# A change to a kernel

A Trainium2 kernel in raw Bass for eight cores. Each change is traced through the code before it is run; then its result is given, and at the end why.

## The inputs

From the reference program:

~~~python
D_MODEL = 2048
BATCH = 4
SEQ = 2048
DEPTH = 1
DEC_BATCH = 4
DEC_SEQ = 8192
N_MEM = 256
D_MIX = D_MODEL
EPS = 1e-6
SSD_WIDTH = D_MIX // 2
SSD_HEAD_DIM = 64
SSD_HEADS = SSD_WIDTH // SSD_HEAD_DIM
SSD_GROUPS = 2
SSD_STATE = 128
SSD_CHUNK = 128
D_CONV = 5
CONV_CH = SSD_WIDTH + 2 * SSD_GROUPS * SSD_STATE
DT_MIN = 1e-3
DT_MAX = 1e-1
ATT_WIDTH = D_MIX // 4
ATT_HEAD_DIM = 64
ATT_HEADS = ATT_WIDTH // ATT_HEAD_DIM
ATT_KV_HEADS = 2
WINDOW = 128
BLOCK = 128
MEM_WIDTH = D_MIX - SSD_WIDTH - ATT_WIDTH
MEM_HEADS = 4
MEM_HEAD_DIM = MEM_WIDTH // MEM_HEADS
IN_SIZES = (CONV_CH, SSD_WIDTH, 2 * SSD_HEADS,
            ATT_HEADS * ATT_HEAD_DIM, ATT_KV_HEADS * ATT_HEAD_DIM, ATT_KV_HEADS * ATT_HEAD_DIM, ATT_WIDTH,
            MEM_WIDTH, MEM_WIDTH)
D_IN = sum(IN_SIZES)
def setup_inputs(seed: int = 0) -> dict:
    key = jax.random.key(seed)
    ks = jax.random.split(key, 24)
    f32 = jnp.float32
    def nrm(k, shape, scale):
        return jax.random.normal(k, shape, f32) * scale
    u = jax.random.uniform(ks[8], (DEPTH, 2, SSD_HEADS), f32)
    dt0 = jnp.exp(u * (math.log(DT_MAX) - math.log(DT_MIN)) + math.log(DT_MIN))
    return {
        'x_prompt': nrm(ks[0], (BATCH, SEQ, D_MODEL), 1.0),
        'x_sample': nrm(ks[1], (DEC_BATCH, DEC_SEQ, D_MODEL), 1.0),
        'mem_prompt': nrm(ks[2], (BATCH, N_MEM, D_MODEL), 1.0),
        'mem_sample': nrm(ks[3], (DEC_BATCH, N_MEM, D_MODEL), 1.0),
        'norm_g': 1.0 + nrm(ks[4], (DEPTH, D_MODEL), 0.02),
        'w_in': nrm(ks[5], (DEPTH, D_MODEL, D_IN), D_MODEL ** -0.5),
        'conv_w': nrm(ks[6], (DEPTH, D_CONV, CONV_CH), D_CONV ** -0.5),
        'conv_b': nrm(ks[7], (DEPTH, CONV_CH), 0.02),
        'dt_bias': dt0 + jnp.log(-jnp.expm1(-dt0)),
        'a_log': jnp.log(jax.random.uniform(ks[9], (DEPTH, 2, SSD_HEADS), f32, minval=1.0, maxval=16.0)),
        'd_skip': 1.0 + nrm(ks[10], (DEPTH, SSD_HEADS), 0.02),
        'ssd_norm_g': 1.0 + nrm(ks[11], (DEPTH, SSD_WIDTH), 0.02),
        'q_norm_g': 1.0 + nrm(ks[12], (DEPTH, ATT_HEAD_DIM), 0.02),
        'k_norm_g': 1.0 + nrm(ks[13], (DEPTH, ATT_HEAD_DIM), 0.02),
        'sink': nrm(ks[14], (DEPTH, ATT_HEADS), 0.5),
        'mem_norm_g': 1.0 + nrm(ks[15], (DEPTH, D_MODEL), 0.02),
        'w_mem_kv': nrm(ks[16], (DEPTH, D_MODEL, 2 * MEM_WIDTH), D_MODEL ** -0.5),
        'mq_norm_g': 1.0 + nrm(ks[17], (DEPTH, MEM_HEAD_DIM), 0.02),
        'mk_norm_g': 1.0 + nrm(ks[18], (DEPTH, MEM_HEAD_DIM), 0.02),
        'w_out': nrm(ks[19], (DEPTH, D_MIX, D_MODEL), D_MIX ** -0.5),
    }
~~~

## The kernel

This version passes the check below. Parts that the changes do not touch are left out, as marked.

~~~python
import numpy as np
from contextlib import ExitStack
import concourse.bass as bass
import concourse.mybir as mybir
from concourse.bass_utils import run_bass_kernel_spmd
F32 = mybir.dt.float32
BF16 = mybir.dt.bfloat16
AF = mybir.ActivationFunctionType
ALU = mybir.AluOpType
AX = mybir.AxisListType
D = 2048
KC = 16
NMEM = 256
EPS = 1e-6
XF, XB, XW, XS, BT, BC, SB, REC = 0, 1024, 2048, 3072, 4096, 4352, 4864, 5888
HALF_TOK, HALF_OUT, HALF_MEM, HALVES = 0, 13, 21, 25
# ... lines 17 to 27 left out
class Sig:
# ... lines 29 to 38 left out
    def at(self, *event):
        if self.counting:
            return self.sem, self.value.get(event, 0)
        return self.sem, self.value[event]
    def all(self):
        return self.sem, max(self.value.values(), default=0)
# ... lines 45 to 57 left out
    def matmul(self, *a, **k):
        return self
# ... lines 60 to 63 left out
    def tensor_tensor(self, *a, **k):
        return self
# ... lines 66 to 69 left out
    def tensor_copy(self, *a, **k):
        return self
# ... lines 72 to 77 left out
    def memset(self, *a, **k):
        return self
    def dma_start(self, *a, **k):
        return self
    def wait_ge(self, *a, **k):
        return self
    def then_inc(self, *a, **k):
        return self
def build_program(segs):
# ... lines 87 to 92 left out
    def din(name, shape, dt=F32):
        return nc.dram_tensor(name, list(shape), dt, kind="ExternalInput").ap()
    xs = [din(f"x{i}", [T, D]) for i, (T, H) in enumerate(segs)]
# ... lines 96 to 104 left out
    dtb_d = din("dtb", [1, 32])
    alog_d = din("alog", [1, 32])
    dskip_d = din("dskip", [1, 16])
    gq_d = din("gq", [1, 64])
    gk_d = din("gk", [1, 64])
    sink_d = din("sink", [1, 8])
    gmq_d = din("gmq", [1, 128])
    gmk_d = din("gmk", [1, 128])
    cmat_d = din("cmat", [128, 5, 128])
    alibi_d = din("alibi", [128, 6, 512])
    ys = [nc.dram_tensor(f"y{i}", [H, D], F32, kind="ExternalOutput").ap() for i, (T, H) in enumerate(segs)]
    wb = nc.dram_tensor("wb", [HALVES, 128, 4096], BF16, kind="Internal").ap()
# ... lines 117 to 119 left out
    with ExitStack() as es:
        def sb(name, shape, dt, stack=es):
            return stack.enter_context(nc.sbuf_tensor(name, list(shape), dt))
# ... lines 123 to 125 left out
        def sig(name, by=1):
            s = Sig(es.enter_context(nc.semaphore(name)), by)
            sigs.append(s)
            return s
        def bank(name):
            s = Bank(es.enter_context(nc.semaphore(name)))
            sigs.append(s)
            return s
        cmat_b = sb("cmat_b", [128, 5, 128], BF16)
        dtb_bc = sb("dtb_bc", [128, 32], F32)
# ... lines 136 to 144 stand in the diff
        rstdx = sb("rstdx", [128, 2], F32)
        with ExitStack() as sweep_a:
            cmat_f = sb("cmat_f", [128, 3, 128], F32, sweep_a)
            wf = sb("wf", [128, 12, KC, 128], BF16, sweep_a)
            hnT = sb("hnT", [128, 8, KC, 128], BF16, sweep_a)
            xin = sb("xin", [128, 2, D], F32, sweep_a)
            u = sb("u", [128, 15, 516], BF16, sweep_a)
            Dw = sb("Dw", [128, 12, 5, 128], BF16, sweep_a)
            cv = sb("cv", [128, 2, 12, 512], BF16, sweep_a)
            rec_a = sb("rec_a", [128, 2, 4352], BF16, sweep_a)
            xtok = sb("xtok", [128, 1024], BF16, sweep_a)
            xw = sb("xw", [128, 1024], BF16, sweep_a)
            Sa = sb("Sa", [128, 1024], F32, sweep_a)
# ... lines 158 to 170 stand in the diff
            gs = sb("gs", [128, KC], F32, sweep_a)
            gm = sb("gm", [128, KC], F32, sweep_a)
            convw = sb("convw_s", [128, 12, 5], F32, sweep_a)
            convb = sb("convb_s", [128, 12], F32, sweep_a)
        wring = sb("wring", [128, 4, 4096], BF16)
        hnB = sb("hnB", [128, 4, KC, 128], BF16)
        zs = sb("zs", [128, 6, D], BF16)
        hnL = sb("hnL", [128, KC, 128], BF16)
        qT = sb("qT", [128, 8, 512], BF16)
# ... lines 180 to 185 left out
        X = sb("X", [128, 2, 16, 128], BF16)
        E = sb("E", [128, 16, 128], BF16)
        PT = sb("PT", [128, 2, 3, 512], BF16)
        PmT = sb("PmT", [128, 2, 512], BF16)
        CBm = sb("CBm", [128, 2, 2, 128], BF16)
        yo = sb("yo", [128, 512], F32)
        yg = sb("yg", [128, 1024], F32)
        oall = sb("oall", [128, D], BF16)
        S = sb("S", [128, 1024], F32)
        Sbf = sb("Sbf", [128, 1024], BF16)
        res = sb("res", [128, 4, 512], F32)
        mkT = sb("mkT", [128, 2, 4, NMEM], BF16)
        mvaug = sb("mvaug", [128, 2, 2, 4, 129], BF16)
        alibi_b = sb("alibi_b", [128, 6, 512], BF16)
        sq = sb("sq", [128, 512], F32)
        qn = sb("qn", [128, 2, 512], BF16)
        kt = sb("kt", [128, 128], F32)
        ssn = sb("ssn", [128, 2, 8], F32)
        rstdn = sb("rstdn", [128, 2, 8], F32)
        den = sb("den", [128, 4, 4], F32)
        ss2 = sb("ss2", [128, 2], F32)
        rs2 = sb("rs2", [128, 2], F32)
        psA = [ps(f"psA{i}", [128, 512], F32) for i in range(4)]
        psT = ps("psT", [128, 2048], BF16)
        psY = ps("psY", [128, 1024], F32)
        pv = psT[:].rearrange("p (k n) -> p k n", n=128)
        identb = cmat_b[:, 0, :]
        Tf_f, Tb_f = cmat_f[:, 1, :], cmat_f[:, 2, :]
        Tf_b, Tb_b = cmat_b[:, 1, :], cmat_b[:, 2, :]
        Lf_b, Lb_b = cmat_b[:, 3, :], cmat_b[:, 4, :]
        def bc(ap, shape, axis):
            return ap.unsqueeze(axis).broadcast_to(list(shape))
        def heads64(ap):
            return ap.rearrange("p (h d) -> p h d", d=64)
        A = [bank(f"A{i}_empty") for i in range(4)]
        T = [bank(f"T{i}_empty") for i in range(2)]
        Y = [bank(f"Y{i}_empty") for i in range(2)]
        d_const = sig("d_const", 16)
# ... lines 224 to 230 stand in the diff
        d_dt = [sig(f"d_dt{i}", 16) for i in range(3)]
        d_sb = sig("d_sb", 16)
        d_alibi = sig("d_alibi", 16)
        d_xm = [sig(f"d_xm{i}", 16) for i in range(2)]
        d_w = [sig(f"d_w{i}", 16) for i in range(4)]
        d_hn = [sig(f"d_hn{i}", 16) for i in range(5)]
        d_ck = [sig(f"d_ck{i}", 16) for i in range(2)]
        d_res = [sig(f"d_res{i}", 16) for i in range(4)]
        d_y = [sig(f"d_y{i}", 16) for i in range(4)]
        p_hnT = sig("p_hnT")
        p_feat = sig("p_feat")
        p_conv = sig("p_conv")
        p_dt = sig("p_dt")
        p_cum = sig("p_cum")
# ... lines 245 to 268 left out
        v_par = sig("v_par")
        v_wf = sig("v_wf")
        v_Dw = sig("v_Dw")
# ... lines 272 to 287 left out
        g_par = sig("g_par")
# ... lines 289 to 319 left out
        conv_no = {k: n for n, k in enumerate(sorted(conv_at, key=lambda k: (conv_at[k], feat_no[k])))}
# ... lines 321 to 339 left out
        for (si_, ch_), n_ in chunk_no.items():
            if 0 < ch_ <= own[si_]:
                d_sb_before[n_], before_ = before_, n_
# ... lines 343 to 358 left out
        ob_of = {k: n for n, k in enumerate(CH)}
# ... lines 360 to 403 left out
        for t_ in range(len(BTL)):
            slots_ = dense_of(t_)
            keys_ = blocks_b(t_)
            for c_ in range(4):
# ... lines 408 to 412 left out
                for i_, units_ in enumerate(mine_):
# ... lines 414 to 438 left out
        for g_, key_ in enumerate(group_key):
# ... lines 440 to 444 left out
        for ob_, (si_, ch_) in enumerate(CH):
            kbs_ = keys_of(si_, ch_)
            uses_ = [("cb",)] + [("s", 0, kb) for kb in kbs_[:2]] + [("s", 0, kb) for kb in kbs_[2:]] + [("s", 1, kb) for kb in kbs_]
            uses_ += [("seg", hq) for hq in range(4)] + [("pv", 0), ("pv", 1), ("ms", 0), ("ms", 1), ("mpv", 0), ("mpv", 1)]
            uses_ += [("y", 0), ("off", 0, 0), ("off", 0, 1), ("y", 1), ("off", 1, 0), ("off", 1, 1), ("st", 0), ("st", 1)]
            for use_ in uses_:
                acc_of[(ob_,) + use_] = turn % 4
                turn += 1
        def wait_sweep_a(e):
            e.wait_ge(*p_sta.all())
            e.wait_ge(*a_Sa.all())
# ... lines 456 to 463 stand in the diff
                si, b = norm_of[n]
                if n >= 2:
                    e.wait_ge(*a_hn.at(n - 2))
                e.dma_start(out=xin[:, n % 2, :], in_=xs[si][b * 128:(b + 1) * 128, :]).then_inc(*d_x[n % 2](n))
        def sp_wf(e, cb):
            if cb >= 2:
                e.wait_ge(*v_wf.at(cb - 2))
            e.dma_start(out=wf_stage(cb), in_=w_feat[cb]).then_inc(*d_wf[cb % 2](cb))
        def wf_stage(cb):
# ... lines 473 to 480 left out
        def sp_bg_in(e, q):
            if q < n_quarters:
                if q >= 2:
                    e.wait_ge(*v_bg.at(q - 2))
                e.dma_start(out=bg_in[:, q % 2, :], in_=w_big[q // 4, :, q % 4 * 1024:(q % 4 + 1) * 1024]).then_inc(*d_bgin[q % 2](q))
        def sp_setup(e):
            sp_x(e, 0)
            e.dma_start(out=gn[:], in_=g_norm).then_inc(*d_const("gn"))
            e.dma_start(out=cmat_f[:], in_=cmat_d[:, 0:3, :]).then_inc(*d_const("cmat"))
            e.dma_start(out=bg_in[:, 1, 0:256].rearrange("p (a n) -> p a n", n=128), in_=cmat_d[:, 3:5, :]).then_inc(*d_const("strict"))
            sp_wf(e, 0)
            sp_x(e, 1)
            e.wait_ge(*g_par.at("gs"))
            e.dma_start(out=gs[:, 0:8], in_=g_ssd).then_inc(*d_const("gs"))
            e.dma_start(out=gm[:], in_=g_mem).then_inc(*d_const("gm"))
# ... lines 496 to 504 stand in the diff
            sp_x(e, 3)
            for cb in range(3, 12):
                sp_wf(e, cb)
                if cb in (4, 6):
                    sp_x(e, cb // 2 + 2)
            e.wait_ge(*v_par.at("wdt"))
            sp_bg_in(e, 0)
            sp_bg_in(e, 1)
        def sp_hn(e, n):
            si, b = norm_of[n]
            if b <= own[si]:
                e.wait_ge(*T[0].at("hn", n))
                e.wait_ge(*T[1].at("hn", n))
                e.dma_start(out=hn_st[kv_no(si, b)], in_=hnT[:, norm_slot(n)]).then_inc(*d_hnst[norm_slot(n)](n))
        def sp_chunk(e, kind, si, ch):
            n = chunk_no[si, ch]
            if kind == "tr" and ch < own[si]:
                ob, c, p = ob_of[si, ch], ch % 4, AT.index((si, ch // 4))
                e.wait_ge(*A[2 + conv_no[si, ch // 4, 11] % 2].at("cv", si, ch // 4, 11))
                e.dma_start(out=ck_st[ob, :, BC:SB].rearrange("p (b n) -> p b n", n=128),
                            in_=cv[:, p % 2, 8:12, c * 128:(c + 1) * 128]).then_inc(*d_bc[p % 2](n))
                e.wait_ge(*v_dt.at("wgt", p))
                e.dma_start(out=dt_st[ob], in_=dq[:, p % 3, c, 0:3, :].rearrange("p f h -> p (f h)")).then_inc(*d_dt[p % 3](n))
                e.wait_ge(*v_rec.at(n))
                e.wait_ge(*T[1].at("bt", n))
                e.dma_start(out=ck_st[ob, :, 0:BC], in_=rec_a[:, n % 2, :]).then_inc(*d_rec[n % 2](n))
            if kind == "st" and ch <= own[si]:
                e.wait_ge(*a_Sa.at(n))
                e.dma_start(out=ck_st[ob_of[si, ch - 1], :, SB:REC], in_=Sa_bf[:]).then_inc(*d_sb(n))
        def sp_sweep_a(e):
            sp_setup(e)
            for j in range(n_slots):
                p, si, ti, cb = slot_a(j)
                if j < n_feat and p + 1 < len(AT):
                    if cb in (0, 2, 4, 6):
                        sp_x(e, 4 * p + 6 + cb // 2)
                    if cb in (1, 3, 5, 7):
                        sp_hn(e, 4 * p + 4 + cb // 2)
                for step in chunk_steps.get(j - 1, []):
# ... lines 544 to 550 stand in the diff
        def pe_norm(e, n):
            e.wait_ge(*a_hn.at(n))
            for h in range(2):
                e.wait_ge(*T[h].free_for("hn", n))
                for k in range(8 * h, 8 * h + 8):
                    ins = e.transpose(out=pv[:, k, :], in_=hn[:, k * 128:(k + 1) * 128], identity=identb)
                ins.then_inc(*p_hnT(n, h))
        def pe_feat(e, j):
            p, si, ti, cb = slot_a(j)
# ... lines 560 to 568 left out
            for k in range(KC):
                ins = e.matmul(psA[j % 2][:, 0:n * 128].rearrange("p (s n) -> p s n", n=128), lhsT=wf[:, cb, k, :], rhs=hnT[:, s0:s0 + n, k, :],
                               start=k == 0, stop=k == KC - 1)
            ins.then_inc(*p_feat(j))
        def pe_conv(e, si, ti, cb):
            j, n = feat_no[si, ti, cb], conv_no[si, ti, cb]
            if n == 0:
                e.wait_ge(*v_Dw.at())
# ... lines 577 to 579 left out
            for k in range(5):
                ins = e.matmul(psA[2 + n % 2][:], lhsT=Dw[:, cb, k, :], rhs=u[:, j % 15, k:k + 512], start=k == 0, stop=k == 4)
            ins.then_inc(*p_conv(si, ti, cb))
        def pe_dt(e, p):
            e.wait_ge(*Y[1].free_for("dt", p))
            if p == 0:
                e.wait_ge(*v_par.at("wdt"))
            pd = psY[:, 512:640].rearrange("p (c n) -> p c n", n=32)
            for i in range(4):
# ... lines 589 to 602 stand in the diff
                e.wait_ge(*A[2 + conv_no[si, ch // 4, 9] % 2].at("cv", si, ch // 4, 9))
                for h, cbs, use in ((0, range(8), "x"), (1, range(8, 10), "bt")):
                    e.wait_ge(*T[h].free_for(use, n))
                    for cb in cbs:
                        ins = e.transpose(out=psT[:, cb * 128:(cb + 1) * 128], in_=cv[:, p % 2, cb, c * 128:(c + 1) * 128], identity=identb)
                    ins.then_inc(*p_ctr(n, h))
            else:
                e.wait_ge(*v_xw.at(n))
                e.wait_ge(*T[1].at("bt", n))
                for g in range(2):
                    e.wait_ge(*Y[g].free_for("S", n))
                    e.matmul(psY[:, g * 512:(g + 1) * 512], lhsT=rec_a[:, n % 2, BT + g * 128:BT + (g + 1) * 128],
# ... lines 615 to 621 stand in the diff
                p, si, ti, cb = slot_a(j)
                if j < n_feat:
                    pe_feat(e, j)
                for key in convs_of.get(j, []):
                    pe_conv(e, *key)
                if j < n_feat and p + 1 < len(AT) and cb in (1, 3, 5, 7):
                    pe_norm(e, 4 * p + 4 + cb // 2)
                if cb == 7 and p < len(AT) and p or cb == 1 and p == len(AT):
                    pe_cum(e, p - 1)
# ... lines 631 to 648 left out
        def hn_slot_free(e, n):
            if n >= 8 and norm_of[n - 8][1] <= own[norm_of[n - 8][0]]:
                e.wait_ge(*d_hnst[norm_slot(n)].at(n - 8))
# ... lines 652 to 662 left out
        def act_conv(e, si, ti, cb):
            n, p = conv_no[si, ti, cb], AT.index((si, ti))
            e.wait_ge(*p_conv.at(si, ti, cb))
            if cb == 8 and p >= 2 and stored(p - 2):
                e.wait_ge(*d_bc[p % 2].at(last_chunk(p - 2)))
# ... lines 668 to 674 left out
        def dq_free(e, p):
            if p >= 3:
                n = last_chunk(p - 3)
                e.wait_ge(*(v_rec if stored(p - 3) else v_xw).at(n))
                e.wait_ge(*Y[1].at("S", n if chunk_of[n][1] else n - 1))
                if stored(p - 3):
                    e.wait_ge(*d_dt[p % 3].at(n))
        def act_exps(e, p):
            if p < len(AT):
                e.wait_ge(*Y[1].at("dt", p))
# ... lines 685 to 687 left out
                e.activation(out=dq[:, p % 3, :, 3, :], in_=dtmp[:], func=AF.Ln, bias=1.0).then_inc(*a_dt("dtv", p))
            if p:
                q = p - 1
                e.wait_ge(*Y[1].at("cum", q))
                e.activation(out=dq[:, q % 3, :, 1, :], in_=cum[:], func=AF.Exp)
                e.activation(out=dq[:, q % 3, :, 2, :], in_=tot[:], func=AF.Exp)
                e.wait_ge(*v_dt.at("sub", q))
                e.activation(out=dend[:], in_=dend[:], func=AF.Exp).then_inc(*a_dt("end", q))
        def act_chunk_a(e, kind, si, ch):
            n = chunk_no[si, ch]
            if kind == "tr":
                e.wait_ge(*p_ctr.at(n, 1))
                if n >= 2:
                    if chunk_of[n - 2][1]:
                        e.wait_ge(*p_sta.at(n - 2, 1))
                    if chunk_of[n - 2][1] < own[chunk_of[n - 2][0]]:
                        e.wait_ge(*d_rec[n % 2].at(n - 2))
                else:
                    e.wait_ge(*v_wf.all())
                e.activation(out=rec_a[:, n % 2, BT:BC], in_=psT[:, 1024:1280], func=AF.Copy).then_inc(*T[1]("bt", n))
            elif ch <= own[si]:
                e.wait_ge(*Y[1].at("S", n))
                if d_sb_before.get(n) is not None:
                    e.wait_ge(*d_sb.at(d_sb_before[n]))
                e.activation(out=Sa_bf[:], in_=Sa[:], func=AF.Copy).then_inc(*a_Sa(n))
        def act_sweep_a(e):
            e.wait_ge(*d_const.all())
            e.activation(out=A_bc[:], in_=A_bc[:], func=AF.Exp).then_inc(*a_par("A"))
            e.activation(out=esink[:], in_=esink[:], func=AF.Exp).then_inc(*a_par("sink"))
# ... lines 717 to 741 left out
        def dve_wf(e, cb):
            e.wait_ge(*d_wf[cb % 2].at(cb))
            e.tensor_tensor(out=wf[:, cb], in0=wf_stage(cb), in1=bc(gn[:], [128, KC, 128], 2), op=ALU.mult).then_inc(*v_wf(cb))
        def dve_Dw(e, cb):
            for k in range(5):
                ins = e.tensor_scalar_mul(out=Dw[:, cb, k, :], in0=cmat_f[:, 0, :], scalar1=convw[:, cb, k:k + 1])
            if cb == 11:
                ins.then_inc(*v_Dw())
        def dve_dt(e, p):
            e.wait_ge(*p_dt.at(p))
            if p:
                e.wait_ge(*a_dt.at("dtv", p - 1))
            e.tensor_tensor(out=dtmp[:], in0=psY[:, 512:640].rearrange("p (c n) -> p c n", n=32), in1=bc(dtb_bc[:], [128, 4, 32], 1),
                            op=ALU.add).then_inc(*Y[1]("dt", p))
        def dve_cum(e, p):
            e.wait_ge(*p_cum.at(p))
# ... lines 758 to 767 stand in the diff
            if p < len(AT):
                e.wait_ge(*a_dt.at("dtv", p))
                e.tensor_tensor(out=dq[:, p % 3, :, 0, :], in0=dq[:, p % 3, :, 3, :], in1=bc(A_bc[:], [128, 4, 32], 1), op=ALU.mult).then_inc(*v_dt("a4", p))
            if p:
                e.wait_ge(*a_dt.at("end", p - 1))
                e.tensor_tensor(out=dq[:, (p - 1) % 3, :, 4, :], in0=dq[:, (p - 1) % 3, :, 3, :], in1=dend[:], op=ALU.mult).then_inc(*v_dt("wgt", p - 1))
# ... lines 774 to 783 stand in the diff
            if kind == "tr":
                e.wait_ge(*p_ctr.at(n, 0))
                if n:
                    e.wait_ge(*(v_rec.at(n - 1) if chunk_of[n - 1][1] < own[chunk_of[n - 1][0]] else v_xw.at(n - 1)))
                e.tensor_copy(out=xtok[:], in_=psT[:, 0:1024]).then_inc(*T[0]("x", n))
                e.wait_ge(*T[0].at("x", n))
                e.wait_ge(*v_dt.at("wgt", p))
                def scaled(out, by):
                    return e.tensor_tensor(out=heads64(out), in0=heads64(xtok[:]), in1=bc(by, [128, 16, 64], 2), op=ALU.mult)
                if ch:
                    if n:
                        e.wait_ge(*p_sta.at(n - 1 if chunk_of[n - 1][1] else n - 2, 1))
                    scaled(xw[:], dq[:, p % 3, c, 4, 16:32]).then_inc(*v_xw(n))
                if ch < own[si]:
                    if n >= 2 and chunk_of[n - 2][1] < own[chunk_of[n - 2][0]]:
                        e.wait_ge(*d_rec[n % 2].at(n - 2))
                    scaled(rec_a[:, n % 2, XF:XB], dq[:, p % 3, c, 3, 0:16])
                    scaled(rec_a[:, n % 2, XB:XW], dq[:, p % 3, c, 3, 16:32])
                    scaled(rec_a[:, n % 2, XW:XS], dq[:, p % 3, c, 4, 0:16])
                    scaled(rec_a[:, n % 2, XS:BT], dskip_bc[:]).then_inc(*v_rec(n))
            else:
                opening = ch == segs[si][0] // 128 - 1
                if n:
# ... lines 807 to 809 left out
                    e.wait_ge(*Y[1].at("S", before))
                if not opening:
                    e.wait_ge(*a_dt.at("end", p))
                    e.tensor_tensor(out=heads64(Sa[:]), in0=heads64(Sa[:]), in1=bc(dq[:, p % 3, c, 2, 16:32], [128, 16, 64], 2), op=ALU.mult).then_inc(*v_Sa("mul", n))
                    e.wait_ge(*v_Sa.at("mul", n))
                for g in range(2):
                    gs_ = slice(g * 512, (g + 1) * 512)
                    e.wait_ge(*p_sta.at(n, g))
                    if opening:
                        e.tensor_copy(out=Sa[:, gs_], in_=psY[:, gs_]).then_inc(*Y[g]("S", n))
                    else:
                        e.tensor_tensor(out=Sa[:, gs_], in0=Sa[:, gs_], in1=psY[:, gs_], op=ALU.add).then_inc(*Y[g]("S", n))
        def dve_sweep_a(e):
            e.wait_ge(*d_const.all())
            e.tensor_copy(out=cmat_b[:, 0:3, :], in_=cmat_f[:])
            e.tensor_copy(out=cmat_b[:, 3:5, :], in_=bg_in[:, 1, 0:256].rearrange("p (a n) -> p a n", n=128)).then_inc(*v_par("cmat"))
            e.tensor_tensor(out=wdt[:], in0=wdt_f, in1=bc(gn[:], [128, KC, 32], 2), op=ALU.mult).then_inc(*v_par("wdt"))
            for n in range(4):
                dve_wf(e, n)
                dve_norm_out(e, n)
# ... lines 830 to 837 stand in the diff
                if p == 0 and cb < 8:
                    dve_wf(e, cb + 4)
                if j < 12:
                    dve_Dw(e, j)
                if j < n_feat and p + 1 < len(AT) and cb in (1, 3, 5, 7):
                    dve_norm_out(e, 4 * p + 4 + cb // 2)
                if cb == 0 and p:
                    dve_dts(e, p - 1)
                if cb == 7 and p < len(AT) and p or cb == 1 and p == len(AT):
# ... lines 847 to 855 left out
        def pool_norm(e, n):
# ... lines 857 to 860 left out
            e.tensor_scalar(out=r, in0=ssx[:, n % 2:n % 2 + 1], scalar1=1.0 / D, scalar2=EPS, op0=ALU.mult, op1=ALU.add).then_inc(*g_rx("mean", n))
            e.wait_ge(*g_rx.at("mean", n))
            e.tensor_tensor(out=r, in0=r, in1=mhalf[:, 0:1], op=ALU.pow).then_inc(*g_rx(n))
        def pool_u(e, j):
# ... lines 865 to 867 left out
            if not halo_only(si, ti, cb):
                if first(si, ti):
                    e.memset(here[:, 514:516], 0.0).then_inc(*g_u("right", si, ti, cb))
                else:
                    e.tensor_copy(out=here[:, 514:516], in_=u[:, feat_no[si, ti + 1, cb] % 15, 2:4]).then_inc(*g_u("right", si, ti, cb))
            if not first(si, ti) and (si, ti + 1, cb) in conv_no:
                above = u[:, feat_no[si, ti + 1, cb] % 15]
                e.tensor_copy(out=above[:, 0:2], in_=here[:, 512:514]).then_inc(*g_u("left", si, ti + 1, cb))
            if ti == 0:
# ... lines 877 to 889 stand in the diff
                    pool_u(e, j)
        def unit_psum(u):
            b = unit_no[u] % 2
            return Y[b], psY[:, b * 512:(b + 1) * 512]
        def unit_ob(u):
            return ob_of[u[1], u[2]]
        def oT_of(ob):
            return hnB[:, ob % 4] if ob >= len(CH) - 4 else oT[:, ob % 5]
        def recf(ob):
# ... lines 899 to 922 left out
        def sp_group(e, g):
            if g < len(group_key):
                for i, h in enumerate(half_no[g]):
                    if h >= 4:
                        e.wait_ge(*p_unit.at(group_last[half_group[h - 4]]))
                    e.dma_start(out=wring[:, h % 4, :], in_=wb[halves_of(group_key[g])[i]]).then_inc(*d_w[h % 4](h))
# ... lines 929 to 937 left out
                    e.wait_ge(*A[acc_of[ob - 2, "off", 1, 1]].at("off", ob - 2, 1, 1))
                    if not opening(ob - 2):
                        e.wait_ge(*v_S.at("mul", ob - 2))
                e.dma_start(out=dts[:, ob % 2, :], in_=dt_st[ob]).then_inc(*d_ck[ob % 2]("steps", ob))
                e.dma_start(out=rec[:, ob % 2, :], in_=ck_st[ob]).then_inc(*d_ck[ob % 2](ob))
        def sp_res(e, n):
            (kind, i), si, blk = res_of[n]
            if n >= 4:
                e.wait_ge(*d_y[n % 4].at(n - 4))
# ... lines 947 to 954 stand in the diff
            for ob in range(4):
                sp_hn_back(e, ob)
            wait_sweep_a(e)
            e.dma_start(out=zs[:].rearrange("p a n -> p (a n)")[:, 0:6144].bitcast(F32).rearrange("p (a n) -> p a n", n=512), in_=alibi_d).then_inc(*d_alibi())
            for m, (si, mb) in enumerate(MEMB):
                if m >= 2:
                    e.wait_ge(*a_hn.at("m", m - 2))
                e.dma_start(out=xm(m), in_=mems[si][mb * 128:(mb + 1) * 128, :]).then_inc(*d_xm[m % 2](m))
            sp_hn_beyond(e, 0)
            for ob in range(2):
                e.wait_ge(*a_hn.at("m", len(MEMB) - 2 + ob))
                sp_rec(e, ob)
            for stage in plan_b:
                if stage[0] == "unit":
                    u = stage[1]
                    g = group_no[u]
# ... lines 971 to 983 left out
            for s in d_y:
                e.wait_ge(*s.all())
        def pe_unit(e, u):
# ... lines 987 to 1008 left out
            for k in range(KC):
                if kind == "kv":
                    ins = e.matmul(psum[:, 0:256], lhsT=src[:, k, :], rhs=wring[:, halves[0] % 4, k * 256:(k + 1) * 256], start=k == 0, stop=k == KC - 1)
                else:
                    ins = e.matmul(psum, lhsT=src[:, k, :], rhs=wring[:, halves[k // 8] % 4, k % 8 * 512:(k % 8 + 1) * 512], start=k == 0, stop=k == KC - 1)
            ins.then_inc(*p_unit(u))
        def pe_ntr(e, u):
# ... lines 1016 to 1019 left out
            for i in range(1 if u[0][0] == "kv" else 4):
                ins = e.transpose(out=psum[:, i * 128:(i + 1) * 128], in_=qn[:, n % 2, i * 128:(i + 1) * 128], identity=identb)
            ins.then_inc(*p_ntr(u))
        def pe_memory(e, m):
            e.wait_ge(*a_hn.at("m", m))
            for h in range(2):
                e.wait_ge(*T[h].free_for("hn", "m", m))
                for k in range(8 * h, 8 * h + 8):
                    ins = e.transpose(out=pv[:, k, :], in_=oall[:, k * 128:(k + 1) * 128], identity=identb)
                ins.then_inc(*p_hnT("m", m, h))
# ... lines 1030 to 1045 left out
        def pe_pv(e, ob, g):
# ... lines 1047 to 1052 left out
            for r in range(4):
                for n, kb in enumerate(kbs):
                    ins = e.matmul(po[:, r, :], lhsT=PT[:, g, kb - ch + 1, r * 128:(r + 1) * 128], rhs=vaug[:, kv_no(si, kb) % 12, g, :],
                                   start=n == 0, stop=n == len(kbs) - 1)
            ins.then_inc(*p_pv(ob, g))
        def pe_ms(e, ob, mc):
# ... lines 1059 to 1062 left out
            for h in range(4):
                ins = e.matmul(psum[:, h * 128:(h + 1) * 128], lhsT=mkT[:, si, h, mc * 128:(mc + 1) * 128], rhs=mqT[:, ob % 6, h * 128:(h + 1) * 128],
                               start=True, stop=True)
            ins.then_inc(*p_ms(ob, mc))
        def pe_mpv(e, ob, hp):
# ... lines 1068 to 1072 left out
            for hh in range(2):
                for mc in range(2):
                    h = 2 * hp + hh
                    ins = e.matmul(po[:, hh, :], lhsT=PmT[:, mc, h * 128:(h + 1) * 128], rhs=mvaug[:, si, mc, h, :], start=mc == 0, stop=mc == 1)
            ins.then_inc(*p_mpv(ob, hp))
        def pe_y(e, ob, g):
# ... lines 1079 to 1083 left out
            for h in range(8 * g, 8 * g + 8):
                out = psum[:, (h - 8 * g) * 64:(h - 8 * g + 1) * 64]
                e.matmul(out, lhsT=E[:, h, :], rhs=r[:, XF + h * 64:XF + (h + 1) * 64], start=False, stop=False)
                ins = e.matmul(out, lhsT=X[:, 1, h, :], rhs=r[:, XB + h * 64:XB + (h + 1) * 64], start=False, stop=h == 8 * g + 7)
            ins.then_inc(*p_y(ob, g))
# ... lines 1089 to 1103 left out
        def pe_otr(e, ob):
            e.wait_ge(*a_o.at(ob))
            e.wait_ge(*acc(ob, "mpv", 1)[0].at("mo", ob, 1))
            for h in range(2):
                e.wait_ge(*T[h].free_for("o", ob))
                for k in range(8 * h, 8 * h + 8):
                    ins = e.transpose(out=pv[:, k, :], in_=oall[:, k * 128:(k + 1) * 128], identity=identb)
                ins.then_inc(*p_otr(ob, h))
        def pe_step(e, step, ob):
            r = rec[:, ob % 2]
            if step == "s0":
# ... lines 1115 to 1117 left out
                for g in range(2):
                    ins = e.matmul(psum[:, g * 128:(g + 1) * 128], lhsT=r[:, BC + g * 128:BC + (g + 1) * 128],
                                   rhs=r[:, BC + (2 + g) * 128:BC + (3 + g) * 128], start=True, stop=True)
                ins.then_inc(*p_cb(ob))
# ... lines 1122 to 1154 left out
        def pe_sweep_b(e):
            e.wait_ge(*g_par.at("aug"))
            e.wait_ge(*v_par.at("alibi"))
# ... lines 1158 to 1227 left out
        def act_on(e, ob):
# ... lines 1229 to 1231 left out
            for g in range(2):
                gs_ = slice(g * 512, (g + 1) * 512)
                ins = e.activation(out=oall[:, gs_], in_=yg[:, gs_], func=AF.Identity, scale=rs2[:, g:g + 1])
            ins.then_inc(*a_o(ob))
# ... lines 1236 to 1283 left out
        def dve_unit(e, u):
            (kind, i), si, blk = u
            Yb, psum = unit_psum(u)
            if kind == "z":
# ... lines 1288 to 1291 left out
                e.scalar_tensor_tensor(out=zs[:, ob % 6, i * 512:(i + 1) * 512], in0=sq[:], scalar=1.0, in1=psum, op0=ALU.add, op1=ALU.mult).then_inc(*Yb("unit", u))
# ... lines 1293 to 1304 left out
        def dve_scale(e, u):
# ... lines 1306 to 1315 left out
            if kind in ("q", "mq"):
                e.tensor_tensor(out=out, in0=p3, in1=by, op=ALU.mult).then_inc(*Yb("unit", u))
                return
            mid, gain = (kt, gq_bc) if kind == "kv" else (yo, gmq_bc)
# ... lines 1320 to 1322 left out
            e.tensor_tensor(out=m3, in0=p3, in1=by, op=ALU.mult).then_inc(*Yb("unit", u))
            e.wait_ge(*Yb.at("unit", u))
            e.tensor_tensor(out=out, in0=m3, in1=bc(gain[:], [128, nh, hd], 1), op=ALU.mult).then_inc(*v_qn(n))
# ... lines 1326 to 1342 left out
        def dve_X(e, ob, d, half):
# ... lines 1344 to 1349 left out
            e.tensor_tensor(out=X[:, d, h0:h0 + 8, :], in0=bc(recf(ob)[:, d * 16 + h0:d * 16 + h0 + 8], [128, 8, 128], 2),
                            in1=bc((Tf_b, Tb_b)[d], [128, 8, 128], 1), op=ALU.mult).then_inc(*v_X(ob, d, half))
        def dve_M(e, ob, hq):
# ... lines 1353 to 1355 left out
            e.tensor_tensor(out=X[:, 1, hs, :], in0=E[:, hs, :], in1=bc(CBm[:, 1, hq // 2, :], [128, 4, 128], 1), op=ALU.mult).then_inc(*v_M("b", ob, hq))
            e.wait_ge(*v_M.at("b", ob, hq))
            e.tensor_tensor(out=E[:, hs, :], in0=E[:, hs, :], in1=bc(CBm[:, 0, hq // 2, :], [128, 4, 128], 1), op=ALU.mult).then_inc(*v_M(ob, hq))
        def dve_pv(e, ob, g):
# ... lines 1360 to 1363 left out
            e.tensor_tensor(out=dn, in0=po[:, :, 64], in1=esink[:, 4 * g:4 * g + 4], op=ALU.add).then_inc(*v_den("sum", ob, g))
# ... lines 1365 to 1369 left out
            for r in range(4):
                c0 = 1024 + (4 * g + r) * 64
                ins = e.scalar_tensor_tensor(out=oall[:, c0:c0 + 64], in0=po[:, r, 0:64], scalar=dn[:, r:r + 1], in1=zs[:, ob % 6, c0:c0 + 64],
                                             op0=ALU.mult, op1=ALU.mult)
            ins.then_inc(*Ab("o", ob, g))
        def dve_mpv(e, ob, hp):
# ... lines 1376 to 1381 left out
            for hh in range(2):
                c0 = 1536 + (2 * hp + hh) * 128
                ins = e.scalar_tensor_tensor(out=oall[:, c0:c0 + 128], in0=po[:, hh, 0:128], scalar=dn[:, hh:hh + 1], in1=zs[:, ob % 6, c0:c0 + 128],
                                             op0=ALU.mult, op1=ALU.mult)
            ins.then_inc(*Ab("mo", ob, hp))
        def dve_off(e, ob, g, d):
# ... lines 1388 to 1394 left out
            e.tensor_tensor(out=heads64(out[:]), in0=heads64(psum[:]), in1=bc(by, [128, 8, 64], 2), op=ALU.mult).then_inc(*done)
# ... lines 1396 to 1400 left out
        def dve_gate(e, ob, g):
# ... lines 1402 to 1409 left out
            e.tensor_tensor(out=yg[:, gs_], in0=yo[:], in1=zs[:, ob % 6, gs_], op=ALU.mult).then_inc(*v_y("g", ob, g))
        def dve_step(e, step, ob):
            if step == "s0":
# ... lines 1413 to 1421 left out
                e.tensor_tensor(out=CBm[:, 0, :, :], in0=cbp, in1=bc(Tf_b, [128, 2, 128], 1), op=ALU.mult)
                e.tensor_tensor(out=CBm[:, 1, :, :], in0=cbp, in1=bc(Tb_b, [128, 2, 128], 1), op=ALU.mult).then_inc(*Ab("CB", ob))
# ... lines 1424 to 1437 left out
            elif step == "s6":
                dve_off(e, ob, 0, 0)
                dve_y(e, ob, 0)
                if not opening(ob):
                    e.wait_ge(*a_Sbf.at(ob - 1))
                    e.tensor_tensor(out=heads64(S[:]), in0=heads64(S[:]), in1=bc(recf(ob)[:, 64:80], [128, 16, 64], 2), op=ALU.mult).then_inc(*v_S("mul", ob))
# ... lines 1444 to 1458 left out
                    Ab, psum = acc(ob, "st", g)
                    gs_ = slice(g * 512, (g + 1) * 512)
                    e.wait_ge(*p_st.at(ob, g))
                    if opening(ob):
                        e.tensor_copy(out=S[:, gs_], in_=psum[:]).then_inc(*Ab("S", ob, g))
                    else:
                        e.tensor_tensor(out=S[:, gs_], in0=S[:, gs_], in1=psum[:], op=ALU.add).then_inc(*Ab("S", ob, g))
                dve_X(e, ob + 1, 1, 1)
        def dve_sweep_b(e):
            wait_sweep_a(e)
            e.wait_ge(*d_alibi.at())
            e.tensor_copy(out=alibi_b[:], in_=zs[:].rearrange("p a n -> p (a n)")[:, 0:6144].bitcast(F32).rearrange("p (a n) -> p a n", n=512)).then_inc(*v_par("alibi"))
            for m in range(len(MEMB)):
                e.wait_ge(*p_hnT.at("m", m, 0))
                e.tensor_copy(out=oT[:, m, 0:8, :], in_=pv[:, 0:8, :]).then_inc(*T[0]("hn", "m", m))
            e.wait_ge(*v_par.at("alibi"))
            for stage in plan_b:
                if stage[0] == "unit":
                    dve_unit(e, stage[1])
                elif stage[0] == "scale":
                    dve_scale(e, stage[1])
                elif stage[0] == "ntr":
                    dve_ntr(e, stage[1])
                elif stage[0] == "x0":
                    for d in range(2):
                        for half in range(2):
                            dve_X(e, 0, d, half)
                elif stage[0] in STEPS:
                    dve_step(e, *stage)
        def pool_memory(e, m):
# ... lines 1489 to 1492 left out
            e.tensor_scalar(out=r, in0=ssx[:, m % 2:m % 2 + 1], scalar1=1.0 / D, scalar2=EPS, op0=ALU.mult, op1=ALU.add).then_inc(*g_rx("m mean", m))
            e.wait_ge(*g_rx.at("m mean", m))
            e.tensor_tensor(out=r, in0=r, in1=mhalf[:, 0:1], op=ALU.pow).then_inc(*g_rx("m", m))
        def pool_unit(e, u):
# ... lines 1497 to 1501 left out
            elif u in norm_unit:
# ... lines 1503 to 1509 left out
                e.tensor_scalar(out=r, in0=ssn[:, n % 2, 0:nh], scalar1=1.0 / hd, scalar2=EPS, op0=ALU.mult, op1=ALU.add).then_inc(*g_rs("mean", n))
                e.wait_ge(*g_rs.at("mean", n))
                e.tensor_tensor(out=r, in0=r, in1=mhalf[:, 0:nh], op=ALU.pow).then_inc(*g_rs(n))
        def pool_sweep_b(e):
            wait_sweep_a(e)
            e.memset(vaug[:, :, :, 64:65], 2.0)
            e.memset(mvaug[:, :, :, :, 128:129], 2.0).then_inc(*g_par("aug"))
            for m in range(len(MEMB)):
                pool_memory(e, m)
            for stage in plan_b:
                if stage[0] == "unit":
                    pool_unit(e, stage[1])
                elif stage[0] == "s9":
# ... lines 1523 to 1526 left out
                    e.tensor_scalar(out=rs2[:], in0=ss2[:], scalar1=1.0 / 512, scalar2=4 * EPS, op0=ALU.mult, op1=ALU.add).then_inc(*g_y("mean", ob))
# ... lines 1528 to 1556 left out
def _consts():
# ... lines 1558 to 1566 left out
    t_ = i[None, :]
    for o in range(3):
        dist = np.abs(t_ - s_ - 128 * (o - 1)).astype(np.float32)
# ... lines 1570 to 1581 left out
def _core_params(p, rev):
# ... lines 1583 to 1585 left out
    dtb = p["dt_bias"].reshape(2, 16)
    alog = p["a_log"].reshape(2, 16)
    convw = p["conv_w"]
    if rev:
        dt_f, dt_b = dt_b, dt_f
        dtb = dtb[::-1]
        alog = alog[::-1]
# ... lines 1593 to 1598 left out
    out = {
# ... lines 1600 to 1607 left out
        "dtb": np.ascontiguousarray(dtb.reshape(1, 32)),
        "alog": np.ascontiguousarray(alog.reshape(1, 32)),
        "dskip": p["d_skip"].reshape(1, 16),
        "gq": p["q_norm_g"].reshape(1, 64),
        "gk": p["k_norm_g"].reshape(1, 64),
        "sink": p["sink"].reshape(1, 8),
        "gmq": p["mq_norm_g"].reshape(1, 128),
        "gmk": p["mk_norm_g"].reshape(1, 128),
        "cmat": cmat,
        "alibi": al,
    }
    return {k_: np.ascontiguousarray(v_, dtype=f) for k_, v_ in out.items()}
_PARAM_NAMES = ("norm_g", "w_in", "conv_w", "conv_b", "dt_bias", "a_log", "d_skip", "ssd_norm_g", "q_norm_g",
                "k_norm_g", "sink", "mem_norm_g", "w_mem_kv", "mq_norm_g", "mk_norm_g", "w_out")
def run_layer(seq_groups, params, n_pairs):
# ... lines 1623 to 1627 left out
    for c in range(2 * n_pairs):
        kk, par = c // 2, c % 2
        m = dict(cp[par])
        for i, (x, mem) in enumerate(seq_groups):
# ... lines 1632 to 1637 left out
    for i, (x, mem) in enumerate(seq_groups):
# ... lines 1639 to 1654 left out
~~~

## The check

Each version is built for the chip and then run in the instruction-level simulator with its race detector on. The run must end, and the outputs must be finite and agree with the reference within bounds. A version can fail by a data race, a semaphore race, a deadlock, NaN or inf, wrong values, a read of memory that it has not written, or a refusal by the build. The simulator fills memory that was never written with NaN and refuses most reads of bytes that still belong to an earlier tile.

## Change 1, to the kernel above

~~~diff
--- before.py
+++ after.py
@@ -136,9 +136,7 @@
         A_bc = sb("A_bc", [128, 32], F32)
         dskip_bc = sb("dskip_bc", [128, 16], F32)
         gq_bc = sb("gq_bc", [128, 64], F32)
-        gk_bc = sb("gk_bc", [128, 64], F32)
         gmq_bc = sb("gmq_bc", [128, 128], F32)
-        gmk_bc = sb("gmk_bc", [128, 128], F32)
         esink = sb("esink", [128, 8], F32)
         mhalf = sb("mhalf", [128, 8], F32)
         ssx = sb("ssx", [128, 2], F32)
@@ -158,13 +156,15 @@
             Sa_bf = sb("Sa_bf", [128, 1024], BF16, sweep_a)
             hn = sb("hn", [128, D], BF16, sweep_a)
             bg_in = sb("bg_in", [128, 2, 1024], F32, sweep_a)
-            bg_out = sb("bg_out", [128, 1024], BF16, sweep_a)
+            bg_out = sb("bg_out", [128, 2, 1024], BF16, sweep_a)
             dq = sb("dq", [128, 3, 4, 5, 32], F32, sweep_a)
             dtmp = sb("dtmp", [128, 4, 32], F32, sweep_a)
             cum = sb("cum", [128, 4, 32], F32, sweep_a)
             tot = sb("tot", [128, 4, 32], F32, sweep_a)
             dend = sb("dend", [128, 4, 32], F32, sweep_a)
-            onesf = sb("onesf", [128, 128], F32, sweep_a)
+            onesf = cmat_f[:, 0, :]
+            gk_bc = cum[:].rearrange("p c n -> p (c n)")[:, 0:64]
+            gmk_bc = dend[:].rearrange("p c n -> p (c n)")
             wdt_f = bg_in[:, 0, 0:512].rearrange("p (k n) -> p k n", n=32)
             wdt = sb("wdt", [128, KC, 32], BF16, sweep_a)
             gn = sb("gn", [128, KC], F32, sweep_a)
@@ -224,7 +224,7 @@
         d_x = [sig(f"d_x{i}", 16) for i in range(2)]
         d_wf = [sig(f"d_wf{i}", 16) for i in range(2)]
         d_bgin = [sig(f"d_bgin{i}", 16) for i in range(2)]
-        d_bgout = sig("d_bgout", 16)
+        d_bgout = [sig(f"d_bgout{i}", 16) for i in range(2)]
         d_hnst = [sig(f"d_hnst{i}", 16) for i in range(8)]
         d_rec = [sig(f"d_rec{i}", 16) for i in range(2)]
         d_bc = [sig(f"d_bc{i}", 16) for i in range(2)]
@@ -456,8 +456,7 @@
             e.wait_ge(*Y[1].at("S", len(chunk_no) - 2))
             e.wait_ge(*v_rec.all())
             e.wait_ge(*g_u.all())
-            e.wait_ge(*d_bgout.all())
-            for s in d_hnst + d_rec + d_bc + d_dt + [d_sb]:
+            for s in d_bgout + d_hnst + d_rec + d_bc + d_dt + [d_sb]:
                 e.wait_ge(*s.all())
         def sp_x(e, n):
             if n < len(norm_of):
@@ -496,9 +495,9 @@
             e.dma_start(out=convw[:], in_=convw_d).then_inc(*d_const("convw"))
             e.dma_start(out=convb[:], in_=convb_d).then_inc(*d_const("convb"))
             e.dma_start(out=wdt_f, in_=w_dt).then_inc(*d_const("wdt"))
-            for t_, d_, n_ in ((dtb_bc, dtb_d, "dtb"), (A_bc, alog_d, "alog"), (dskip_bc, dskip_d, "dskip"), (gq_bc, gq_d, "gq"),
-                               (gk_bc, gk_d, "gk"), (esink, sink_d, "sink"), (gmq_bc, gmq_d, "gmq"), (gmk_bc, gmk_d, "gmk")):
-                e.dma_start(out=t_[:], in_=d_.partition_broadcast(128)).then_inc(*d_const(n_))
+            for t_, d_, n_ in ((dtb_bc[:], dtb_d, "dtb"), (A_bc[:], alog_d, "alog"), (dskip_bc[:], dskip_d, "dskip"), (gq_bc[:], gq_d, "gq"),
+                               (gk_bc, gk_d, "gk"), (esink[:], sink_d, "sink"), (gmq_bc[:], gmq_d, "gmq"), (gmk_bc, gmk_d, "gmk")):
+                e.dma_start(out=t_, in_=d_.partition_broadcast(128)).then_inc(*d_const(n_))
             sp_wf(e, 1)
             sp_x(e, 2)
             sp_wf(e, 2)
@@ -544,7 +543,7 @@
                     sp_chunk(e, *step)
                 for q in prep_of.get(j, []):
                     e.wait_ge(*v_bg.at(q))
-                    e.dma_start(out=wb[q // 4, :, q % 4 * 1024:(q % 4 + 1) * 1024], in_=bg_out[:]).then_inc(*d_bgout(q))
+                    e.dma_start(out=wb[q // 4, :, q % 4 * 1024:(q % 4 + 1) * 1024], in_=bg_out[:, q % 2, :]).then_inc(*d_bgout[q % 2](q))
                     sp_bg_in(e, q + 2)
             for step in chunk_steps.get(n_slots - 1, []):
                 sp_chunk(e, *step)
@@ -589,14 +588,18 @@
                 for k in range(KC):
                     ins = e.matmul(pd[:, i, :], lhsT=hnT[:, p % 2 * 4 + i, k, :], rhs=wdt[:, k, :], start=k == 0, stop=k == KC - 1)
             ins.then_inc(*p_dt(p))
+        def cum_psum():
+            return [psY[:, c:c + 128].rearrange("p (c n) -> p c n", n=32) for c in (512, 640)]
         def pe_cum(e, p):
             e.wait_ge(*v_dt.at("a4", p))
             e.wait_ge(*Y[1].free_for("cum", p))
-            pc = psY[:, 512:896].rearrange("p (c j n) -> p c j n", j=3, n=32)
-            for i in range(4):
-                for j, lh in enumerate((Tf_f, Tb_f, onesf[:])):
-                    ins = e.matmul(pc[:, i, j, :], lhsT=lh, rhs=dq[:, p % 3, i, 0, :], start=True, stop=True)
-            ins.then_inc(*p_cum(p))
+            if p == 0:
+                e.wait_ge(*g_par.at("ones"))
+            pc, pt = cum_psum()
+            a = dq[:, p % 3, :, 0, :]
+            e.matmul(pc[:, :, 0:16], lhsT=Tf_f, rhs=a[:, :, 0:16], start=True, stop=True)
+            e.matmul(pc[:, :, 16:32], lhsT=Tb_f, rhs=a[:, :, 16:32], start=True, stop=True)
+            e.matmul(pt, lhsT=onesf, rhs=a, start=True, stop=True).then_inc(*p_cum(p))
         def pe_chunk_a(e, kind, si, ch):
             n, p, c = chunk_no[si, ch], AT.index((si, ch // 4)), ch % 4
             if kind == "tr":
@@ -615,7 +618,6 @@
                              rhs=xw[:, g * 512:(g + 1) * 512], start=True, stop=True).then_inc(*p_sta(n, g))
         def pe_sweep_a(e):
             e.wait_ge(*v_par.at("cmat"))
-            e.wait_ge(*g_par.at("ones"))
             for n in range(4):
                 pe_norm(e, n)
             for j in range(n_slots):
@@ -758,10 +760,9 @@
             if p:
                 e.wait_ge(*a_dt.at("end", p - 1))
                 e.wait_ge(*v_dt.at("wgt", p - 1))
-            pc = psY[:, 512:896].rearrange("p (c j n) -> p c j n", j=3, n=32)
-            e.tensor_copy(out=cum[:, :, 0:16], in_=pc[:, :, 0, 0:16])
-            e.tensor_copy(out=tot[:], in_=pc[:, :, 2, :])
-            e.tensor_copy(out=cum[:, :, 16:32], in_=pc[:, :, 1, 16:32]).then_inc(*Y[1]("cum", p))
+            pc, pt = cum_psum()
+            e.tensor_copy(out=tot[:], in_=pt)
+            e.tensor_copy(out=cum[:], in_=pc).then_inc(*Y[1]("cum", p))
             e.wait_ge(*Y[1].at("cum", p))
             e.tensor_tensor(out=dend[:], in0=tot[:], in1=cum[:], op=ALU.subtract).then_inc(*v_dt("sub", p))
         def dve_dts(e, p):
@@ -774,10 +775,10 @@
         def dve_bg(e, q):
             h, i, gcol, width = quarter_of(q)
             e.wait_ge(*d_bgin[q % 2].at(q))
-            if q:
-                e.wait_ge(*d_bgout.at(q - 1))
+            if q >= 2:
+                e.wait_ge(*d_bgout[q % 2].at(q - 2))
             k = 1024 // width
-            e.tensor_tensor(out=bg_out[:].rearrange("p (k n) -> p k n", n=width), in0=bg_in[:, q % 2, :].rearrange("p (k n) -> p k n", n=width),
+            e.tensor_tensor(out=bg_out[:, q % 2, :].rearrange("p (k n) -> p k n", n=width), in0=bg_in[:, q % 2, :].rearrange("p (k n) -> p k n", n=width),
                             in1=bc(gcol, [128, k, width], 2), op=ALU.mult).then_inc(*v_bg(q))
         def dve_chunk_a(e, kind, si, ch):
             n, p, c = chunk_no[si, ch], AT.index((si, ch // 4)), ch % 4
@@ -830,8 +831,8 @@
             e.wait_ge(*a_par.at("sink"))
             e.tensor_scalar_mul(out=A_bc[:], in0=A_bc[:], scalar1=-1.0).then_inc(*v_par("A"))
             e.tensor_scalar_mul(out=esink[:], in0=esink[:], scalar1=2.0)
-            e.tensor_tensor(out=gq_bc[:], in0=gq_bc[:], in1=gk_bc[:], op=ALU.mult)
-            e.tensor_tensor(out=gmq_bc[:], in0=gmq_bc[:], in1=gmk_bc[:], op=ALU.mult).then_inc(*v_par("gains"))
+            e.tensor_tensor(out=gq_bc[:], in0=gq_bc[:], in1=gk_bc, op=ALU.mult)
+            e.tensor_tensor(out=gmq_bc[:], in0=gmq_bc[:], in1=gmk_bc, op=ALU.mult).then_inc(*v_par("gains"))
             e.wait_ge(*v_par.at("gains"))
             for j in range(n_slots):
                 p, si, ti, cb = slot_a(j)
@@ -877,13 +878,15 @@
                 e.memset(here[:, 0:2], 0.0).then_inc(*g_u("left", si, ti, cb))
         def pool_sweep_a(e):
             e.memset(mhalf[:], -0.5).then_inc(*g_par("mhalf"))
-            e.memset(onesf[:], 1.0).then_inc(*g_par("ones"))
             e.memset(gs[:], 1.0).then_inc(*g_par("gs"))
             e.wait_ge(*g_par.at("gs"))
             for n in range(4):
                 pool_norm(e, n)
             for j in range(n_slots):
                 p, si, ti, cb = slot_a(j)
+                if j == 12:
+                    e.wait_ge(*v_Dw.at())
+                    e.memset(onesf, 1.0).then_inc(*g_par("ones"))
                 if j < n_feat and p + 1 < len(AT) and cb in (0, 2, 4, 6):
                     pool_norm(e, 4 * p + 4 + cb // 2)
                 if j < n_feat:
@@ -947,8 +950,7 @@
             e.dma_start(out=res[:, n % 4, :], in_=xs[si][blk * 128:(blk + 1) * 128, i * 512:(i + 1) * 512]).then_inc(*d_res[n % 4](n))
         def sp_sweep_b(e):
             e.wait_ge(*p_feat.at(n_feat - 1))
-            e.wait_ge(*d_bgout.all())
-            for s in d_hnst:
+            for s in d_bgout + d_hnst:
                 e.wait_ge(*s.all())
             sp_group(e, 0)
             sp_group(e, 1)
~~~

### Trace

1. Hunks in order.
 - `gk_bc` and `gmk_bc` lose their own persistent tensors.
 - `bg_out` becomes `[128, 2, 1024]`. `onesf` becomes `cmat_f[:, 0, :]`, `gk_bc` a view of `cum`, `gmk_bc` a view of `dend`.
 - `d_bgout` becomes two semaphores; both sweep-end waits take the list.
 - The parameter DMA loop takes access patterns instead of tensors.
 - The quarter store reads `bg_out[:, q % 2, :]`.
 - `pe_cum` issues three matmuls instead of twelve, into psY columns 512:640 and 640:768. The `ones` wait moves from the start of `pe_sweep_a` to `pe_cum(0)`.
 - `dve_cum` does two copies instead of three.
 - `dve_bg` waits on q-2 instead of q-1.
 - The Pool memset of `onesf` moves to slot j == 12, after `v_Dw`.

2. Space. Sweep A grows, so the bytes per partition are added.
 - Persistent: cmat_b 1280, dtb 128, A 128, dskip 64, gq 256, gmq 512, esink 32, mhalf 32, ssx 8, rstdx 8. Sum 2448.
 - Sweep A: cmat_f 1536, wf 49152, hnT 32768, xin 16384, u 15480, Dw 15360, cv 24576, rec_a 17408, xtok 2048, xw 2048, Sa 4096, Sa_bf 2048, hn 4096, bg_in 8192, bg_out 4096, dq 7680, four step tensors 2048, wdt 1024, gn, gs and gm 192, convw 240, convb 48. Sum 210520.
 - Total 212968; the old total was 212200. The Trainium skill's SBUF page gives about 208 KiB usable, that is 212992, so 24 bytes remain. Rounding each tensor to 16 bytes adds 8 for `u`, 8 for `ssx` and 8 for `rstdx`, which lands exactly on 212992. Rounding to 32 would add 88 and exceed it. The printed lines show no rounding, so the plain sum fits, but this is the thinnest margin in the change.

3. Does the memset of `onesf` destroy the identity while something still needs it? Printed readers of `cmat_f[:, 0, :]` are `e.tensor_copy(out=cmat_b[:, 0:3, :], in_=cmat_f[:])` at the start of the DVE sweep and `dve_Dw`, which runs for j = 0 to 11. `if cb == 11: ins.then_inc(*v_Dw())` sits on the last of the 60 multiplies, after the copy on the same FIFO engine. Pool does `e.wait_ge(*v_Dw.at())` before the memset. The transposes use `identb`, which is in `cmat_b`. The DMA into `cmat_f` precedes everything through DVE's `d_const.all()`. The overwrite is ordered.

4. Who reads ones, and when? `pe_cum(0)` is reached at cb == 7 with p = 1, j = 17. With a single tile it is reached at cb == 1 with p = len(AT), j = 13. It waits `g_par.at("ones")`, and Pool makes that increment at j = 12. Later `pe_cum` calls follow on the same PE queue, and nothing rewrites `onesf` in sweep A. Values on `g_par` are now mhalf 1, gs 2, ones 3, aug 4, all from Pool in that order; SP's wait for `gs` needs 2, which only the second increment can reach. Sound.

5. Can Pool's new wait close a cycle? Pool at j = 12 needs DVE through j = 11. DVE there needs d_wf loads and `dve_norm_out` for n = 4 to 7, whose `pool_norm` calls were at j = 0, 2, 4, 6 and whose transposes were at PE slots 1, 3, 5, 7. All precede Pool's slot 12. PE's first convolution already needs `v_Dw`, and it asks nothing of Pool beyond earlier slots in the printed lines. No cycle appears.

6. Gains in borrowed memory. The DMAs write `cum` flat columns 0:64 and all 128 of `dend`; shapes [128, 64] and [128, 128] match the broadcast sources. DVE waits `d_const.all()`, then multiplies with `in1=gk_bc` and `in1=gmk_bc`, and waits `v_par.at("gains")` before the slot loop. The first writes of `cum` and `dend` are in `dve_cum(0)`, behind that wait. ACT writes `dend` only after `v_dt.at("sub", q)`. Sweep B takes only `gq_bc` and `gmq_bc` in the printed lines. The gains are consumed before the step code arrives.

7. The cumulative matmuls. `a = dq[:, p % 3, :, 0, :]` is [128, 4, 32] with row step 160. `pc[:, :, 0:16]` takes 4 × 16 columns at step 32, from `Tf_f`; the second matmul fills 16:32 from `Tb_f`; the third writes 128 contiguous columns from ones. The old copies kept Tf for 0:16, Tb for 16:32 and ones for the totals, so the numbers are the same. Outputs stay within 512:768, inside one 2 KiB bank of fp32, and partitions come from dim 0. Does `start=True` three times in one bank lose anything? The PSUM page says `first_mm` clears bits and not data; each output is one matmul with no accumulation afterwards, and the three column sets are disjoint. The product stands.

8. `dve_cum`. The copies are [128, 4, 32] to [128, 4, 32], with `p_cum` waited before; that increment sits on the last matmul, and matmuls complete in program order. `Y[1]("cum", p)` is on the second copy, after both PSUM reads, so PE cannot reuse the bank early. The subtraction waits for that event. Overwriting `tot` and `cum` for p > 0 waits `a_dt.at("end", p - 1)`, which ACT increments after its exponentials of both.

9. The two-slot quarter ring.
 - q = 0: no wait, writes slot 0, `v_bg`; SP stores and increments d_bgout[0] to 16. q = 1 uses slot 1 and d_bgout[1] to 16.
 - q = 2 waits d_bgout[0] for event 0, value 16, then rewrites slot 0.
 - A middle q = 50 waits d_bgout[0] for event 48, the 25th, value 400. The last q = 99, if all 25 halves are prepared, waits event 97 on d_bgout[1].
 
 Could two DMAs on one semaphore be in flight? Store q + 2 follows `v_bg.at(q + 2)`, which follows DVE's wait for store q. So each semaphore has one DMA outstanding, as the DMA page asks. `bg_in` reuse still waits `v_bg.at(q - 2)`.

10. Readers of `wb` and reuse of sweep A memory. `for s in d_bgout + d_hnst` waits both totals before `sp_group(e, 0)`; `wait_sweep_a` does likewise. `wring` lies over `cmat_f`, which now holds ones. The last `pe_cum` follows `p_feat(n_feat - 1)`, so is it still running when `wring` is loaded? SP first finishes `sp_sweep_a`, whose stored chunks of the last tile wait `v_dt.at("wgt", p)`; that depends on dend, on `Y[1]("cum")` and so on `p_cum`. The ones matmul now carries that increment. Closed by that chain.

11. Remaining references. Uses of `d_bgout`, `onesf` or `gk_bc` inside omitted lines cannot be judged. The memset, the copies and the fp32 matmuls use legal engines and memories, all starting at partition 0.

12. No ordering or value fault was found. The riskiest new access is Pool's memset over the identity, closed by `e.wait_ge(*v_Dw.at())` and, for its reader, by `e.wait_ge(*g_par.at("ones"))`. What remains is a refusal for space if allocation rounds more coarsely than 16 bytes. The forecast is a pass.

Verdict before the run: it passes the check (chance of passing: 82 in 100).

### Result

The version was refused by the build.

~~~text
AssertionError: ran out of SBUF while allocating tensor convw_s (dt.float32[128, 12, 5]); need 240B, have 96B (base=229248, top=229344)
  line 1654, in kernel: outs = run_layer([(np.asarray(x_sample), np.asarray(mem_sample)), (np.asarray(x_prompt), np.asarray(mem_prompt))],
  line 1627, in run_layer: nc = build_program(segs)
  line 173, in build_program: convw = sb("convw_s", [128, 12, 5], F32, sweep_a)
  line 122, in sb: return stack.enter_context(nc.sbuf_tensor(name, list(shape), dt))
~~~

## Trying a fix

The build refuses `convw_s`: it needs 240 B, but base 229248 to top 229344 leaves 96 B. `convb_s` then needs 48 B more. The change saves 512 B for `onesf`, 256 B for `gk_bc` and 512 B for `gmk_bc`, but doubling `bg_out` adds 2048 B: 768 B net. Step 2 summed the named tensors exactly, yet compared them with 212992 B; 212680 B of them precede `convw_s`, so the base includes 16568 B of reserve and padding. Before any padding, a repair must free at least 192 B. `convw` is read only by `dve_Dw` in the printed lines, through slot 11, while `tot` is first written in `dve_cum(0)`. Placing the 60 weights in `tot` removes all 240 B and keeps both quarter slots.

~~~diff
--- before.py
+++ after.py
@@ -171,5 +171,5 @@
             gs = sb("gs", [128, KC], F32, sweep_a)
             gm = sb("gm", [128, KC], F32, sweep_a)
-            convw = sb("convw_s", [128, 12, 5], F32, sweep_a)
+            convw = tot[:].rearrange("p c n -> p (c n)")[:, 0:60].rearrange("p (c k) -> p c k", k=5)
             convb = sb("convb_s", [128, 12], F32, sweep_a)
         wring = sb("wring", [128, 4, 4096], BF16)
@@ -493,5 +493,5 @@
             e.dma_start(out=gs[:, 0:8], in_=g_ssd).then_inc(*d_const("gs"))
             e.dma_start(out=gm[:], in_=g_mem).then_inc(*d_const("gm"))
-            e.dma_start(out=convw[:], in_=convw_d).then_inc(*d_const("convw"))
+            e.dma_start(out=convw, in_=convw_d).then_inc(*d_const("convw"))
             e.dma_start(out=convb[:], in_=convb_d).then_inc(*d_const("convb"))
             e.dma_start(out=wdt_f, in_=w_dt).then_inc(*d_const("wdt"))
~~~

Only the 48 B of `convb_s` remain to allocate in the 96 B, or 64 B if rounded. The new risk is overwriting the weights: `dve_cum(0)` waits for `p_cum`, whose matmuls wait for `ones`, which Pool sets only after `v_Dw`, so the last read is ordered first. The DMA is covered by `d_const.all()`. Left-out uses of `d_bgout`, `onesf` or `convw` could still hide a second fault, but that is unlikely. Chance of passing: 88 in 100.

The patched version passed the check.

The pass confirms that the patch cures the refusal and that the weights can share `tot`; the patched version was not run on a chip. It gives up no overlap and no part of the change, and the `ones` wait in `pe_cum` helps to put the last read of the weights before `tot` is rewritten. The forecast's "Only the 48 B of `convb_s` remain to allocate" holds for sweep A alone: `wring` and the later tensors follow.

## Why change 1 failed

The rule comes from the build: at each allocation the base, which includes reserve and padding as well as the printed shapes, plus the new tensor must stay within the top. Taking the net growth of 768 off the failing base puts the passing kernel at 228480 there, with 864 bytes left for the last two tensors of sweep A. That slack protected these lines before the change.

On a chip. The build refuses this version, so no program exists and nothing reaches a chip.

The trace in hindsight. Step 2 went wrong. Its tensor sum, 212968, is right, but it treated "about 208 KiB usable" as exactly 212992 bytes counted from zero, and closed with "The printed lines show no rounding, so the plain sum fits". The skill's SBUF page gives that figure only as approximate. A margin of 24 bytes proves nothing while the start, the top and the padding are unknown.

The step itself computed that 32-byte rounding adds 88 and overflows, then set the result aside because no rounding was printed; an absence from the printed lines is not evidence. The top stands 32 below 229376, and that alone exceeds the 24.

The printed diff also showed the direction: the old total of 212200 had passed and the new one was 768 higher, so nothing proved that the extra space existed. Step 12 named the refusal as the remaining risk yet ranked it below a pass. It also tied the refusal to rounding coarser than 16 bytes, yet with the scratch counted as 16384 even the unpadded sum ends at 229352, 8 above the top.

Steps 3 and 4 hold, and they serve the patched version too: the `v_Dw` wait before `ones` also orders the last read of the weights before `dve_cum(0)` rewrites `tot`.

To carry over. When a change enlarges a buffer and the summed bytes come within a few hundred of an approximate SBUF limit, treat padding and reserved bytes as likely to decide, and credit only the total that the passing version proved.
